# A change to a kernel

A Trainium2 kernel in Tile. Each change is traced through the code before it is run; then its result is given, and at the end why.

## The inputs

From the reference program:

~~~python
D_MODEL = 1024
BATCH = 1
SEQ = 2048
DEPTH = 1
CHUNK = 64
MEM_LEN = 256
FOX_HEADS = 8
FOX_HEAD_DIM = 64
FOX_WIDTH = FOX_HEADS * FOX_HEAD_DIM
POOL_WIDTH = D_MODEL - FOX_WIDTH
POOL_WINDOWS = (2, 4, 8, 16)
POOL_GROUPS = len(POOL_WINDOWS)
POOL_GROUP_DIM = POOL_WIDTH // POOL_GROUPS
IN_COLS = 3 * FOX_WIDTH + POOL_WIDTH + FOX_HEADS
MEM_HEADS = 4
MEM_HEAD_DIM = 128
MEM_WIDTH = MEM_HEADS * MEM_HEAD_DIM
D_FF = ((-(-8 * D_MODEL // 3) + 255) // 256) * 256
Q_BLOCK = 128
EPS = 1e-6
kernel_name = "fox_pool_hybrid_encoder"
_drawn_inputs = setup_inputs
def setup_inputs(seed: int = 0) -> dict:
    key = jax.random.key(seed)
    ks = jax.random.split(key, 24)
    f32 = jnp.float32
    D = D_MODEL
    def nrm(k, shape, fan_in):
        return jax.random.normal(k, shape, f32) * (fan_in ** -0.5)
    def gain(k, shape):
        return 1.0 + 0.05 * jax.random.normal(k, shape, f32)
    return {
        "x": jax.random.normal(ks[0], (BATCH, SEQ, D), f32),
        "mem": jax.random.normal(ks[1], (BATCH, MEM_LEN, D), f32),
        "g_mix": gain(ks[2], (DEPTH, D)),
        "w_in": nrm(ks[3], (DEPTH, D, IN_COLS), D),
        "b_forget": 3.0 + 0.5 * jax.random.normal(ks[4], (DEPTH, FOX_HEADS), f32),
        "g_q_fox": gain(ks[5], (DEPTH, FOX_HEAD_DIM)),
        "g_k_fox": gain(ks[6], (DEPTH, FOX_HEAD_DIM)),
        "w_pool": nrm(ks[7], (DEPTH, POOL_GROUPS, POOL_GROUP_DIM, POOL_GROUP_DIM), POOL_GROUP_DIM),
        "pool_scale": gain(ks[8], (DEPTH, POOL_WIDTH)),
        "w_out": nrm(ks[9], (DEPTH, D, D), D),
        "g_mem_q": gain(ks[10], (DEPTH, D)),
        "g_mem_kv": gain(ks[11], (DEPTH, D)),
        "w_mem_q": nrm(ks[12], (DEPTH, D, MEM_WIDTH), D),
        "w_mem_kv": nrm(ks[13], (DEPTH, D, 2 * MEM_WIDTH), D),
        "g_q_mem": gain(ks[14], (DEPTH, MEM_HEAD_DIM)),
        "g_k_mem": gain(ks[15], (DEPTH, MEM_HEAD_DIM)),
        "w_mem_out": nrm(ks[16], (DEPTH, MEM_WIDTH, D), MEM_WIDTH),
        "g_ffn": gain(ks[17], (DEPTH, D)),
        "w_gate_up": nrm(ks[18], (DEPTH, D, 2 * D_FF), D),
        "w_down": nrm(ks[19], (DEPTH, D_FF, D), D_FF),
    }
def setup_inputs(seed=0):
    import zlib
    import numpy as np
    out = dict(_drawn_inputs(seed))
    spreads = {}
    factors = {'g_q_fox': 6.075,
     'g_k_fox': 5.966,
     'g_mem_q': 8.0,
     'g_mem_kv': 8.0,
     'g_q_mem': 8.0,
     'g_k_mem': 8.0,
     'g_ffn': 8.0}
    for name, (base, spread) in spreads.items():
        noise = np.random.default_rng([zlib.crc32(name.encode()), seed]).standard_normal(out[name].shape)
        drawn = base * np.exp(spread * noise) if base else spread * noise
        out[name] = __import__('jax').numpy.asarray(drawn.astype(out[name].dtype))
    for name, factor in factors.items():
        out[name] = (out[name] * factor).astype(out[name].dtype)
    return out
~~~

## The kernel

This version passes the check below. Parts that the changes do not touch are left out, as marked.

~~~python
from contextlib import ExitStack
import concourse.bass as bass
import concourse.tile as tile
from concourse import mybir
from concourse.masks import make_identity
from concourse._compat import with_exitstack
F32 = mybir.dt.float32
F32R = mybir.dt.float32r
AF = mybir.ActivationFunctionType
ALU = mybir.AluOpType
AX = mybir.AxisListType
PSUM = bass.MemoryType.PSUM
DRAM = bass.MemoryType.DRAM
P = 128
S = 2048
D = 1024
KD = D // P
NT = S // P
# ... lines 19 to 26 left out
FF = 2816
NF = FF // P
EPS = 1e-6
BIG = 3.0e38
# ... lines 31 to 34 left out
def block_kernel(ctx: ExitStack, tc: tile.TileContext, x, xT, memT, cols, rows, w_qkvf, w_p, w_pool, w_out,
                 w_mem_q, w_mem_kv, w_mem_out, w_gu, w_down, g_ffn_row, out):
# ... lines 37 to 39 left out
    act, dve, pool, pe, sp = nc.scalar, nc.vector, nc.gpsimd, nc.tensor, nc.sync
    def opened(stack, name, bufs=1, **kw):
# ... lines 42 to 56 left out
    def rsqrt(outp, ms, inv_n=None):
        if inv_n is not None:
            pool.tensor_scalar(out=ms, in0=ms, scalar1=inv_n, scalar2=EPS, op0=ALU.mult, op1=ALU.add)
# ... lines 60 to 64 left out
    dr = opened(ctx, "dr", space=DRAM)
# ... lines 66 to 82 left out
    def more_constants():
        dve.tensor_copy(identr[:], ident[:])
        dve.tensor_scalar(out=gqf, in0=gqf, scalar1=-(DH ** -0.5), scalar2=None, op0=ALU.mult)
        dve.tensor_scalar(out=gqm[:], in0=gq_mem, scalar1=P ** -0.5, scalar2=None, op0=ALU.mult)
    rstd = cst.tile([P, NT], F32, name="rstd")
    qkT = [[dr.tile([H // 2, P, S], F32, name=f"qkT{n}{c}") for c in "hl"] for n in range(2)]
    vd = dr.tile([H, P, NT, P], F32, name="vd")
    cd = dr.tile([P, P], F32, name="cd")
    ld = [dr.tile([P, 4], F32, name=f"ld{n}") for n in range(4 * H)]
    mkvd = dr.tile([4, P, 1024], F32, name="mkvd")
    catT = [dr.tile([FOXW, 512], F32, name=f"catT{n}") for n in range(4)]
    h1d = [dr.tile([P, D], F32, name=f"h1d{n}") for n in range(NT)]
    h2d = [dr.tile([P, D], F32, name=f"h2d{n}") for n in range(NT)]
    wod = [dr.tile([P, D], F32, name=f"wod{n}") for n in range(NG)]
    wqd = [dr.tile([2, P, MW], F32, name=f"wqd{n}") for n in range(KD)]
    xTk = xT.rearrange("(k p) t -> p k t", p=P)
    B = 256
# ... lines 100 to 108 left out
    class Slots:
        def __init__(self, pl, shape, name, n):
            self.pl, self.shape, self.name = pl, shape, name
            self.free = list(range(n))
        def take(self, dt):
            n = self.free.pop(0)
# ... lines 115 to 117 left out
    def x_load(b, src=xTk, qs=range(4)):
        while len(xlow) > 4:
            xsl.free.append(xlow.pop(0))
        tiles = []
        for q in qs:
            n, raw = xsl.take(F32)
            sp.dma_start(raw[:], src[:, 2 * q:2 * q + 2, b * B:(b + 1) * B])
            tiles.append((n, raw))
        return tiles
    def x_split(tiles, qs=range(4), *after):
        for q in qs:
# ... lines 129 to 133 left out
            xsl.free.append(n)
            xlow.append(m)
            tiles[q] = hi, lo
    def x_part(tiles, k):
        return tuple(t_[:, k % 2] for t_ in tiles[k // 2])
    def x_parts(tiles):
        return tuple(zip(*(x_part(tiles, k) for k in range(KD))))
    def split_gain(hi, lo, raw, gain):
        act.activation(hi, raw, AF.Copy, scale=gain)
        dve.scalar_tensor_tensor(out=lo, in0=raw, scalar=gain, in1=f(hi), op0=ALU.mult, op1=ALU.subtract)
    def split(hi, lo, raw, gain=None, eng=None):
# ... lines 145 to 154 left out
    with ExitStack() as c0:
# ... lines 156 to 162 left out
        def row_stat(i):
            ms = xp.tile([P, 1], F32, tag="ms", name="ms", bufs=2)
            row = xrows.pop(i)[:]
            act.activation(row, row, AF.Square, scale=1.0 / 32.0, accum_out=ms[:])
            rsqrt(rstd[:, i:i + 1], ms[:])
        def mem_square(q, raw):
            sq = zp.tile([P, 4, P], F32, tag="st", name="msq", bufs=4)[:].rearrange("p a c -> p (a c)")
            act.activation(sq, raw.rearrange("p a c -> p (a c)"), AF.Square, scale=1.0 / 32.0)
            msq.append(sq)
# ... lines 172 to 201 left out
        def split_kv(k):
            t_ = slab(k % 3, dt=F32R)
            hi, lo = t_[:, :2 * MW], t_[:, 2 * MW:]
# ... lines 205 to 212 left out
        def split_w_in(k):
# ... lines 214 to 217 left out
            wsl.free.append(n)
# ... lines 219 to 270 left out
        mkv = [t_[:, a] for t_ in mks_ for a in range(2)]
        mkh, mkl = (t_.rearrange("p (h m) -> p h m", h=MH) for t_ in mkv[:2])
        mvh, mvl = (t_.rearrange("p (m c) -> p m c", m=2) for t_ in mkv[2:])
        mks, msk = ([zp.tile([P, MH, P], F32, tag="st", name="mks", bufs=4) for _ in range(2)] for _ in range(2))
        for m in range(2):
            act.activation(mks[m][:].rearrange("p h d -> p (h d)"), kv[m][0][:], AF.Copy, scale=mr[:, m:m + 1])
# ... lines 277 to 280 left out
        def mem_key_norms():
            for m in range(2):
# ... lines 283 to 287 left out
                dve.tensor_tensor(out=mks[m][:], in0=mks[m][:], in1=rk[:].unsqueeze(2).to_broadcast([P, MH, P]),
                                  op=ALU.mult)
# ... lines 290 to 298 left out
        with ExitStack() as c1:
# ... lines 300 to 307 left out
            def scaled(i, zps):
                z = slab(i % 2)
                for n in zps:
                    act.activation(z[:, ZC[n]:ZC[n + 1]], zps[n][:], AF.Copy, scale=rstd[:, i:i + 1])
# ... lines 312 to 321 left out
            def normed_heads(i, z):
# ... lines 323 to 331 left out
                act.activation(qn, z[:, :1024], AF.Square, scale=0.125)
# ... lines 333 to 337 left out
            def gained_heads(z, qn, rq):
                qf = qn.rearrange("p (h d) -> p h d", d=DH)
                qa = qn.rearrange("p (a h d) -> p a h d", a=2, h=H)
                dve.tensor_tensor(out=qf, in0=z[:, :1024].rearrange("p (h d) -> p h d", d=DH),
                                  in1=rq[:].unsqueeze(2).to_broadcast([P, 2 * H, DH]), op=ALU.mult)
                rows_ = slab(2)[:, :1024]
                done = dve.tensor_tensor(out=rows_.rearrange("p (a h d) -> p a h d", a=2, h=H), in0=qa,
                                         in1=gqs[:].unsqueeze(2).to_broadcast([P, 2, H, DH]), op=ALU.mult)
# ... lines 346 to 348 left out
            def to_heads(i, zr, qs):
                rows_, done = zr
                for q in qs:
# ... lines 352 to 357 left out
                    for to, t_ in zip(qkT[q], (hi, lo)):
                        sp.dma_start(to[:, :, i * P:(i + 1) * P].rearrange("e p t -> p e t"), f(t_[:]))
# ... lines 360 to 371 left out
            def load_w_p(k):
                if k < NPRE:
                    raw = zp.tile([P, 4, P], F32, tag="st", name="wpr", bufs=4)
                else:
                    if k == NPRE:
                        wprs.append(xp.tile([P, KD - NPRE, 4, P], F32, tag="xrow", name="wpr", bufs=1))
# ... lines 378 to 382 left out
            def stat_diag(b):
                diag = xp.tile([P, 2, P], F32, tag="xsq", name="diag", bufs=2)[:]
                for j in range(2):
                    dve.tensor_scalar(out=diag[:, j], in0=ident[:], scalar1=rstd[:, 2 * b + j:2 * b + j + 1],
                                      scalar2=None, op0=ALU.mult)
# ... lines 388 to 396 left out
            def columns(b, zs, rb, prev):
                pT = pt.tile([P, NG, HIS + B], F32, tag="pT", name="pT", bufs=2)
                if prev is None:
                    pool.memset(pT[:, :, :HIS], 0.0)
                else:
                    dve.tensor_copy(pT[:, :, :HIS], prev[:, :, B:B + HIS])
                per = NG // len(zs)
                for i, z in enumerate(zs):
                    dve.tensor_tensor(out=pT[:, per * i:per * i + per, HIS:], in0=z[:, :per],
                                      in1=rb.unsqueeze(1).to_broadcast([P, per, B]), op=ALU.mult)
                return pT
            def cumulated():
# ... lines 409 to 415 left out
                dve.scalar_tensor_tensor(out=e[:], in0=mn[:], scalar=2.0, in1=flv, op0=ALU.mult, op1=ALU.subtract)
                act.activation(e[:], e[:], AF.Exp)
                act.activation(e[:], e[:], AF.Ln, bias=ones[:, 0:1], scale=1.0)
# ... lines 419 to 438 left out
            def split_w_mem_q(n, raw):
                hi = zp.tile([P, 4, P], F32, tag="st", name="wqh", bufs=4)[:].rearrange("p a c -> p (a c)")
                split(hi.bitcast(F32R), raw.bitcast(F32R), raw, g_mem_q[:, n:n + 1])
                for a, t_ in enumerate((hi, raw)):
                    sp.dma_start(wqd[n][a], t_)
            NPRE = 6
# ... lines 445 to 447 left out
            for b in range(NB):
                hs, ls = x_parts(xt)
                for j in range(2):
# ... lines 451 to 463 left out
                    else:
# ... lines 465 to 471 left out
                        zps.update(project(i, j, hs, ls, range(1, 4)))
# ... lines 473 to 494 left out
            zs = [zpp.tile([P, 2, B], F32, tag="z", name="zp", bufs=4) for _ in range(NG)]
# ... lines 496 to 512 left out
            for g in range(NG):
                wop_raw.append(pt.tile([P, D], F32, tag="xr", name="wr", bufs=4))
# ... lines 515 to 520 left out
    def load_values(h):
        v = hp.tile([P, NT, P], F32R, tag="v", name="v", bufs=2)
# ... lines 523 to 536 left out
    with xstack:
# ... lines 538 to 557 left out
        def windows(b, pT):
            cur = pT
            mixed = pt.tile([P, NG, B], F32, tag="mixed", name="mixed")
            for st in range(NG):
# ... lines 562 to 564 left out
                dve.tensor_tensor(out=nx[:, st:, lead:], in0=cur[:, st:, lead:],
                                   in1=cur[:, st:, lead - sh:HIS + B - sh], op=ALU.add)
                dve.scalar_tensor_tensor(out=mixed[:, st], in0=nx[:, st, HIS:], scalar=1.0 / (2 * sh),
                                         in1=pT[:, st, HIS:], op0=ALU.mult, op1=ALU.subtract)
                if b == 0:
                    dve.tensor_tensor(out=mixed[:, st, :HIS], in0=nx[:, st, HIS:2 * HIS], in1=pinv[:, st],
                                      op=ALU.mult)
                    dve.tensor_tensor(out=mixed[:, st, :HIS], in0=mixed[:, st, :HIS], in1=pT[:, st, HIS:2 * HIS],
                                      op=ALU.subtract)
                cur = nx
# ... lines 575 to 582 left out
        def out_pool(b, mxh, mxl):
            for j in range(2):
                i = 2 * b + j
                ts = slice(j * P, (j + 1) * P)
                if b < NB - 1:
                    xr = pt.tile([P, D], F32, tag="xr", name="xr", bufs=4)[:]
                    sp.dma_start(xr, x[i * P:(i + 1) * P, :])
                else:
                    xr = x_last[:, j]
                for a in range(2):
# ... lines 593 to 597 left out
                    summed[:] = [dve.tensor_tensor(out=xr[:, as_], in0=ps[:], in1=xr[:, as_], op=ALU.add)]
                (pool if b < NB - 1 else sp).dma_start(h1d[i][:], xr)
        with in_order():
            mixed, mxs, wop = {}, {}, {}
            for n in range(NB + 2):
                if 0 < n < NB:
                    hs, ls = nxt
                    zs = [zpp.tile([P, 2, B], F32, tag="z", name="zp", bufs=4) for _ in range(2)]
# ... lines 606 to 624 left out
                if n == NB:
                    lstack.close()
                    hp = opened(hps, "hp")
                    x_last = hp.tile([P, 2, D], F32, tag="v", name="xr", bufs=2)
# ... lines 629 to 632 left out
                if n - 2 >= 0:
                    out_pool(n - 2, *mxs.pop(n - 2))
                if 0 <= n - 1 < NB:
                    mxs[n - 1] = mixed_parts(mixed.pop(n - 1))
# ... lines 637 to 653 left out
    def load_cat(i):
        c = (wdp.tile([P, NT, P], F32R, tag="wd", name="v", bufs=1) if i == 1 else
             hp.tile([P, NT, P], F32R, tag="v", name="v", bufs=2))
# ... lines 657 to 659 left out
        hi, lo, raw = cats[i][:3]
        dve.tensor_copy(hi, raw)
        sub_hi(lo, raw, hi)
    with ExitStack() as c0:
# ... lines 664 to 670 left out
        def later(n, fn):
            due.append([n, fn])
# ... lines 673 to 678 left out
        def row_tile(b, g, dt):
            n, w_ = f"s{b}g{g}", min(1024, 512 * (b + 1) - 1024 * g)
            t_ = spool.tile([P, 4 * w_ + 2], dt, tag=n, name=n, bufs=1)
            if dt == F32R:
                dve.memset(f(t_[:, 4 * w_:]), 0.0)
            return t_[:, :4 * w_].rearrange("p (q c) -> p q c", q=4)
        masks = {}
        def masked_row(n):
# ... lines 687 to 690 left out
            masks[n] = cm = hp.tile([P, 512], F32, tag="cm", name="cm", bufs=3)
            pool.affine_select(out=cm[:, :w_], in_=heads[h][3][:, 512 * b:512 * b + w_], pattern=[[-1, w_]],
                               compare_op=ALU.is_ge, fill=BIG, base=q * P, channel_multiplier=1)
        def score_items(unit):
            h, b = unit["u"]
            qs, kh, kl, cb, v = unit["head"]
# ... lines 697 to 700 left out
            for q in range(4):
                i = 4 * b + q
                n = (i + 1) * P
                s = [t_[:, q] for t_ in tiles]
                row = 16 * h + 4 * b + q
                cm = masks.pop(row)
                mx = tpool.tile([P, 5], F32, tag="mx", name="mx", bufs=8)
                for c in range(b + 1):
# ... lines 709 to 711 left out
                    for a, kk in enumerate((kh, kl)):
                        pe.matmul(ps[:, :w], lhsT=qs[:, i * P:(i + 1) * P], rhs=kk[:, cs],
                                  start=(a == 0), stop=(a == 1))
                    dve.tensor_tensor_reduce(out=s[c // 2][:, 512 * (c % 2):512 * (c % 2) + w], in0=ps[:, :w], in1=(cm[:, :w] if c == b else cb[:, cs]),
                                             scale=1.0, scalar=BIG, op0=ALU.add, op1=ALU.min, accum_out=mx[:, c:c + 1])
                    if c == b:
# ... lines 718 to 722 left out
                        def expo(s=s, l=l, q=q, ng=ng, n=n, g=0):
                            v_ = s[g][:, :min(1024, n - 1024 * g)]
                            unit["exps"][g].append(act.activation(v_, v_, AF.Exp, bias=ng, scale=-1.0,
# ... lines 726 to 745 left out
        def finish(unit, acc):
# ... lines 747 to 753 left out
            later(SCALE, lambda: scale(unit, fo))
        def scale(unit, fo):
            h, b = unit["u"]
            rows = P if h < H - 1 else DH
            pool.tensor_tensor(out=fo[:rows].rearrange("p (q t) -> p q t", q=4), in0=fo[:rows].rearrange("p (q t) -> p q t", q=4),
                               in1=unit["lb"][:rows].rearrange("p (t q) -> p q t", q=4), op=ALU.mult)
# ... lines 760 to 764 left out
        def value_items(unit):
            h, b = unit["u"]
            v = unit["head"][4]
# ... lines 768 to 770 left out
            state = dict(n=0)
# ... lines 772 to 777 left out
            def step(flush=False):
                for e_ in list(wait):
# ... lines 780 to 783 left out
            for j in range(nk):
# ... lines 785 to 790 left out
                for q in range(q0, 4):
                    t_ = turned(tp[:, q * P:(q + 1) * P], rows[:, q, j % 8 * P:(j % 8 + 1) * P])
                    if j % 8 == 0:
                        needs(t_, exps[q])
# ... lines 795 to 799 left out
                if nchunk[0] % SHARE == 0 and 0 < j < nk - 4 and not (h == H - 1 and b >= 2):
# ... lines 801 to 803 left out
                    pool.tensor_tensor(out=ph[:], in0=pf[:], in1=ones[:, 0:1].to_broadcast([P, 512]), op=ALU.mult)
# ... lines 805 to 808 left out
                wait.append([lag, (j, q0, ph, pl)])
# ... lines 810 to 816 left out
        units = [dict(u=(h, b)) for h in range(H) for b in range(NT // 4)]
        def halves(pl):
            t_ = [slab(n, pl, F32R) for n in range(4)]
            return [(t_[n // 4][:, n % 4 * 512:(n % 4 + 1) * 512], t_[2 + n // 4][:, n % 4 * 512:(n % 4 + 1) * 512])
                        for n in range(8)]
        def load_w_of():
            for n, (hi, lo) in enumerate(halves(hpa)):
# ... lines 824 to 827 left out
        def load_w_q():
            for n, (hi, lo) in enumerate(halves(hpb)):
# ... lines 830 to 833 left out
                if n == KD - 1:
                    last_parts.append(lambda hi=hi, lo=lo, n=n: split(hi, lo, f(lo), g_mem_q[:, n:n + 1]))
        def all_scores():
            for un in units:
# ... lines 838 to 844 left out
                un["head"] = heads[h]
# ... lines 846 to 870 left out
    def viewed(pl, tag, w, eng):
        v_ = pl.tile([P, w + 16], F32R, tag=tag, name=tag, bufs=1)
        eng.memset(f(v_[:, w:]), 0.0)
        return v_[:, :w]
    def turn(bank, src, n, hi, lo, gain=None, after=None):
        for q in range(0, n, 4):
            tp = bank()
            for e_ in range(4):
                if after is None:
                    pe.transpose(tp[:, e_], src[:, q + e_], ident[:])
                else:
                    needs(turned(tp[:, e_], src[:, q + e_]), after)
            if gain is None:
                act.copy(hi(q), tp[:])
                sub_hi(lo(q), tp[:], hi(q))
            else:
                act.activation(hi(q), tp[:], AF.Copy, scale=gain)
                dve.scalar_tensor_tensor(out=lo(q), in0=tp[:], scalar=gain, in1=f(hi(q)), op0=ALU.mult,
                                         op1=ALU.subtract)
    FT = 512
    hTd = [dr.tile([KD, P, FT], F32, name=f"hTd{n}") for n in range(S // FT)]
# ... lines 892 to 898 stand in the diff
    ops = {}
    def slab_op(op):
        n = SLABS.index(op)
        hi, lo = (slab(2 * (n % 2) + c, (hpa, hpb)[n // 2], F32R) for c in range(2))
        ops[op] = [(hi[:, j * FT:(j + 1) * FT], lo[:, j * FT:(j + 1) * FT]) for j in range(4)]
    def token_ops(ps_, j, raw, names, eng=dve):
        x11, x12, x21, x22 = raw
        for n, x_ in enumerate(raw):
            sp.dma_start(x_, hTd[2 * ps_ + n // 2][j + 4 * (n % 2)])
        tt = lambda o, p_, q_, op, e_=dve: e_.tensor_tensor(out=o, in0=p_, in1=q_, op=op)
        def put(nm, v):
            if nm in names:
                split(*ops[nm][j], v)
            elif nm in late_d:
                pool.dma_start(late_d[nm][j][:], v)
        put("x11", x11)
        put("x12", x12)
        put("x22", x22)
        tt(x22, x21, x22, ALU.add)
        tt(x21, x11, x21, ALU.subtract, eng)
        yield
        tt(x11, x22, x11, ALU.subtract)
        put("s2", x11)
        put("s1", x22)
        put("s3", x21)
        tt(x12, x12, x11, ALU.subtract, eng)
        put("s4", x12)
        yield
    LATE = 4
    def turn_normed(i, q, hn, tp, st, after=None):
        for e_ in range(4):
            src = hn[:, e_ * P:(e_ + 1) * P]
            if after is None:
                pe.transpose(tp[:, e_], src, ident[:])
            else:
                needs(turned(tp[:, e_], src), after)
        dve.tensor_tensor(out=st[:], in0=tp[:], in1=gffn[:, q:q + 4].unsqueeze(2).to_broadcast([P, 4, P]), op=ALU.mult)
        pool.dma_start(hTd[i // 4][q:q + 4, :, i % 4 * P:(i % 4 + 1) * P].rearrange("k p t -> p k t"), st[:])
    def raw_in_v(j):
        v = hp.tile([P, 4, FT], F32, tag="v", name="xraw", bufs=2)
        return [v[:, n] for n in range(4)]
    places = []
    def word_pair():
        if not places:
            places.extend(range(8))
        t_ = pair_place(places.pop(0))
        return t_[:, 0], t_[:, 1]
    def weights_raw(t, pl, tag):
        raw = pl.tile([P, KD, 2, P], F32, tag=tag, name="graw", bufs=2 if tag == "v" else 1)
        sp.dma_start(raw[:], w_gu[t].rearrange("p (k a c) -> p k a c", k=KD, a=2))
        return raw
    def weight_steps(raw, w, tie=(), pair=None):
        b = {(kh, a): raw[:, 4 * kh:4 * kh + 4, a] for kh in range(2) for a in range(2)}
        quad = lambda v: v.rearrange("p (k c) -> p k c", k=4)
        sum_ = lambda n: quad(hp.tile([P, FT], F32, tag="cm", name=n, bufs=3)[:])
        def put(nm, v):
            w[nm] = hi, lo = word_pair()
            needs(act.copy(quad(hi), v), *(tie if nm == "t2" else ()))
            sub_hi(quad(lo), v, quad(hi))
        def put_half(v, *names):
            parts = word_pair()
            n = len(names) * B
            hi, lo = (t_[:, :n].rearrange("p (k c) -> p k c", c=P) for t_ in parts)
            act.copy(hi, v)
            sub_hi(lo, v, hi)
            for m, nm in enumerate(names):
                w[nm] = tuple(t_[:, m * B:(m + 1) * B] for t_ in parts)
        sub = lambda o, p_, q_: dve.tensor_tensor(out=o, in0=p_, in1=q_, op=ALU.subtract)
        put("b11", b[0, 0])
        yield
        t1 = sum_("t1")
        sub(t1, b[0, 1], b[0, 0])
        t2 = sum_("t2")
        sub(t2, b[1, 1], t1)
        if pair is None:
            t4 = b[1, 0]
            sub(t4, b[1, 0], t2)
        else:
            t4 = b[0, 0]
            sub(t4, b[1, 0], t2)
            odd = b[1, 0]
            put_half(pair, "h11", "h21")
            both = sum_("ht")
            sub(both[:, :2], odd[:, :2], pair[:, :2])
            sub(both[:, 2:], odd[:, 2:], both[:, :2])
            put_half(both, "ht1", "ht2")
            sub(odd[:, :2], odd[:, 2:], odd[:, :2])
            put_half(odd, "ht3", "h22")
            sub(pair[:, 2:], pair[:, 2:], both[:, 2:])
            put_half(pair[:, 2:], "ht4")
        put("t2", t2)
        yield
        put("t1", t1)
        yield
        sub(b[0, 1], b[1, 1], b[0, 1])
        put("t3", b[0, 1])
        put("t4", t4)
        put("b22", b[1, 1])
        yield
    def weight_ops(raw, tie=(), pair=None):
        w = {}
        for _ in weight_steps(raw, w, tie, pair):
            pass
        return w
    wwp = opened(hps, "wwp")
# ... lines 1004 to 1007 left out
    with ExitStack() as c0:
# ... lines 1009 to 1036 left out
        def query(h1, first=False, row=None):
# ... lines 1038 to 1055 left out
            act.activation(junk, h1[:], AF.Square, scale=1.0 / 32.0, accum_out=ms[:])
# ... lines 1057 to 1061 left out
        def query_norm(r, hTh, hTl):
# ... lines 1063 to 1067 left out
            act.activation(mqt[:, :MW], ps[:], AF.Copy, scale=r[:])
            sq = hp.tile([P, MH, P], F32, tag="cm", name="mqsq", bufs=3)
# ... lines 1070 to 1074 left out
            done = pool.tensor_tensor(out=mq, in0=mq, in1=r4[:].unsqueeze(2).to_broadcast([P, MH, P]), op=ALU.mult)
# ... lines 1076 to 1081 left out
        def softmax(i, mqh, mql, late):
# ... lines 1083 to 1090 left out
            for h in range(MH):
                act.activation(pm[:, h], sc[:, h], AF.Exp, bias=ng[:, h:h + 1], scale=1.0, accum_out=l4[:, h:h + 1])
            dve.reciprocal(l4[:], l4[:])
            eng = dve if late else pool
            done = eng.tensor_tensor(out=pm, in0=pm, in1=l4[:].unsqueeze(2).to_broadcast([P, MH, MEM]), op=ALU.mult)
# ... lines 1096 to 1102 left out
        def mem_values(pTh, pTl):
            moh, mol = (pair_place(n)[:].rearrange("p a (h t) -> p (a h) t", t=B) for n in (5, 6))
            for h2 in range(2):
                mo = bigp.tile([P, 2, B], F32, tag="mo", name="mops", bufs=2)
                for e_ in range(2):
                    h = 2 * h2 + e_
# ... lines 1109 to 1111 left out
                act.copy(moh[:, 2 * h2:2 * h2 + 2], mo[:])
                sub_hi(mol[:, 2 * h2:2 * h2 + 2], mo[:], moh[:, 2 * h2:2 * h2 + 2])
            return moh, mol
        def mem_out(i, h1, mo, a):
# ... lines 1116 to 1122 left out
            if a == 1:
                pool.dma_start(h2d[i][:], h1[:])
# ... lines 1125 to 1130 left out
                act.activation(hn, h1[:], AF.Square, scale=1.0 / 32.0, accum_out=ms[:])
                r = tk.tile([P, 1], F32, tag="fr", name="fr", bufs=2)
                rsqrt(r[:], ms[:])
                done = act.activation(hn, h1[:], AF.Copy, scale=r[:])
                hns[i] = (hn, None) if last else (viewed(ptp, f"pm{i % 2}", D, pool), done)
        hns = {}
        def ffn_turn(i):
            hn, after = hns.pop(i)
            own = h1p.tile([P, KD, P], F32, tag="h1", name="hst", bufs=6) if i == NT - 5 else None
            for q in range(0, KD, 4):
                turn_normed(i, q, hn[:, q * P:(q + 4) * P], bigp.tile([P, 4, P], F32, tag="tp", name="tp2", bufs=2),
                            own[:, q:q + 4] if own is not None else hp.tile([P, 4, P], F32, tag="cm", name="hst", bufs=3),
# ... lines 1143 to 1147 left out
        tokens = lambda n: [next(todo, None) for _ in range(n)]
        with in_order(EN.SP):
# ... lines 1150 to 1160 left out
            mkh, mkl = (t_.rearrange("p (h m) -> p h m", h=MH) for t_ in mkv[:2])
            mvh, mvl = (t_.rearrange("p (m c) -> p m c", m=2) for t_ in mkv[2:])
            wm = {}
            for n in range(NT + 1):
                if n < NT:
                    mqd[n] = query_norm(*qd.pop(n))
                if n - 5 in hns and n < NT:
                    ffn_turn(n - 5)
                ahead = n < 4
                i = n + 2 if ahead else n + 1
                if i < NT and i not in h1s:
                    load_tile(i)
                    if not ahead:
# ... lines 1174 to 1178 left out
                elif n < 4:
                    for h in range(2 * n - 4, 2 * n - 2):
                        for a in range(2):
                            wm[h, a] = hi, lo = [w4.tile([P, 512], F32R, name=f"wm{h}{a}{c}") for c in "hl"]
                            raw = hp.tile([P, 512], F32, tag="cm", name="wmr", bufs=3)
# ... lines 1184 to 1186 left out
                if i % 2 == 1 and 0 <= i < NT:
                    mod[i // 2] = mem_values(*pts.pop(i // 2))
# ... lines 1189 to 1191 left out
                if n == NT:
                    head_raw = weights_raw(0, wdp, "wd")
# ... lines 1194 to 1196 left out
                if 0 <= i < NT:
                    pmd[i] = softmax(i, *qtd.pop(i), i >= NT - 3)
                i = n - 2
                if 0 <= i < NT:
                    if i % 2 == 0:
                        pts[i // 2] = [ptp.tile([P, MH, 2, B], F32R, tag=t, name=t, bufs=1) for t in ("pTh", "pTl")]
                    weights_tm(*pmd.pop(i), *pts[i // 2], i % 2)
# ... lines 1204 to 1206 left out
                if ahead:
# ... lines 1208 to 1212 left out
                if ahead:
                    out_fox(n + 2, 1)
                elif i < NT:
                    mem_out(i, h1s.pop(i), mod[i // 2], 1)
                if n < NT:
                    qtd[n] = query_t(*mqd.pop(n))
                if n >= NT - 1:
                    tokens(1)
            out_mem = lambda i, a: mem_out(i, h1s[i], mod[i // 2], a)
            out_mem(NT - 3, 0)
            tokens(1)
            weights_tm(*pmd.pop(NT - 1), *pts[NT // 2 - 1], 1)
            out_mem(NT - 3, 1)
            mod[NT // 2 - 1] = mem_values(*pts.pop(NT // 2 - 1))
            ffn_turn(NT - 5)
            tokens(1)
            places.extend((0, 1, 2, 3, 4, 5, 6, 7))
            head = {}
            head_steps = weight_steps(head_raw, head)
            for i in range(NT - 2, NT):
                for a in range(2):
                    out_mem(i, a)
                    next(head_steps)
    with hps, ExitStack() as c0:
# ... lines 1237 to 1251 stand in the diff
        def put_late(op):
            for j in range(4):
                hi, lo = ops[op][j]
                needs(act.copy(hi, late_raw[op][j]), *(emptied[:1] if op == "x22" else ()))
                sub_hi(lo, late_raw[op][j], hi)
        quarters = {}
        def quarter_ops(raws, *after):
            wide = [(wdp.tile([P, 4, FT], F32R, tag="wd", name="x12q", bufs=1) if n == 0 else
                     fb.tile([P, 4, FT], F32R, tag=f"x12q{n}", name=f"x12q{n}", bufs=1))[:] for n in range(3)]
            first_ = fb.tile([P, 4, B], F32R, tag="x12f", name="x12f", bufs=1)[:]
            tt = lambda o, p_, q_, op: dve.tensor_tensor(out=o, in0=p_, in1=q_, op=op)
            def put(t_, j, v):
                needs(act.copy(t_[:, j], v), *after)
                sub_hi(t_[:, 2 + j], v, t_[:, j])
            for j in range(2):
                r0, r1 = raws[j], raws[j + 2]
                put(first_, j, r0[:, :B])
                put(wide[0], j, r1)
                tt(r1[:, B:], r0[:, B:], r1[:, B:], ALU.add)
                tt(r0[:, B:], r0[:, :B], r0[:, B:], ALU.subtract)
                tt(r0[:, :B], r1[:, B:], r0[:, :B], ALU.subtract)
                tt(r1[:, :B], r1[:, :B], r0[:, :B], ALU.subtract)
                put(wide[1], j, r1)
                put(wide[2], j, r0)
            part = lambda t_, c: [(t_[:, j, c:c + B], t_[:, 2 + j, c:c + B]) for j in range(2)]
# ... lines 1277 to 1317 stand in the diff
            for j in range(4):
                cs = slice(j * P, (j + 1) * P)
                mm3(ps, (wop[0][:, cs], wop[1][:, cs]), ops_now[xop][j], first and j == 0, j == 3, not first)
        def quarter(ps, wop, xop, first):
            for j in range(2):
                cs = slice(j * P, (j + 1) * P)
                mm3(ps, (wop[0][:, cs], wop[1][:, cs]), quarters[xop][j], first and j == 0, j == 1, not first)
        def gate_up(ps_, between, follow, head, turned=0):
# ... lines 1326 to 1350 stand in the diff
                    next(follow)
                if odd:
                    u, c0, c1 = bank(7)[:, :B], bank(3 * ((t + 1 + turned) % 2) + 2), c[:, B:]
                    s0 = prev["s1"]
                    quarter(u, w["h11"], "a11", True)
                    quarter(c1, w["ht1"], "s1", True)
                    quarter(c0[:, :B], w["h21"], "a12", True)
                    add(s0[:, :B], u)
                    add(s1[:, B:], c1)
# ... lines 1360 to 1368 stand in the diff
                        act_sums(ps_, k, blocks, ("s1", "s2"))
                if odd:
                    quarter(u, w["ht2"], "s2", False)
                    quarter(c1, w["h22"], "s4", False)
                    add(s1[:, :B], u)
                    add(s1[:, :B], c1)
                elif not cur:
                    next(follow)
                if prev:
                    product(prev["b"], prev["w"]["b22"], "s4", False)
                    add(prev["s2"], prev["b"])
                if odd:
                    quarter(u, w["ht3"], "s3", False)
                    quarter(c0[:, B:], w["ht4"], "a22", True)
                    add(s0[:, B:], u)
                    add(s1[:, B:], u)
                    add(s0, c0)
                    for s_ in (s0, s1):
                        act.activation(s_, s_, AF.Silu)
                if prev:
                    dve.tensor_tensor(out=prev["s2"], in0=prev["s2"], in1=prev["s1"], op=ALU.mult)
                    blocks["a12" if last else "a11"] = prev["s2"]
                    pool.dma_start(actd[prev["t"]][2 * ps_][:], prev["s2"])
                    act_sums(ps_, k, blocks, ("s4",) if last else ("s3",))
                if cur:
# ... lines 1394 to 1406 stand in the diff
        def down(ps_, between):
# ... lines 1408 to 1414 stand in the diff
                        (as_("s3"), ws("t3"), X, False, "22"), (as_("s4"), wd(1, 1), Y, False, "12"),
                        (ad(1, 1), ws("t4"), X, False, "21"))
            outs = {}
            step, raw = 0, None
            for n, (xs, wsrc, banks, begins, to) in enumerate(products):
                ps = [bank(m) for m in banks] if begins else held[banks]
                if begins:
                    held = {**(held if n else {}), banks: ps}
                last = n == len(products) - 1
                place = lambda j: (slice((4 * (2 * ps_ + int(to[0]) - 1) + j) * P, (4 * (2 * ps_ + int(to[0]) - 1) + j + 1) * P),
                                   slice((int(to[1]) - 1) * FT, int(to[1]) * FT))
                def part(j, k, x, w):
# ... lines 1427 to 1433 stand in the diff
                def take(j, fresh):
                    o = outs[to][j]
                    dve.tensor_tensor(out=o, in0=ps[j], in1=o, op=ALU.add)
                    if not fresh or to == "21":
                        rows_, cs = place(j)
                        pool.dma_start(out[rows_, cs], o)
                def halves_out(j):
                    o = outs[to][j]
                    rows_, cs = place(j)
                    more = bank(Y[0])[:, :FT // 2]
                    for c, to_ in ((0, ps[j][:, :FT // 2]), (FT // 2, more)):
                        part_ = slice(c, c + FT // 2)
                        for k, (x, w) in kept.items():
                            mm3(to_, (x[0][:, j * P:(j + 1) * P], x[1][:, j * P:(j + 1) * P]),
                                (w[0][:, part_], w[1][:, part_]), c > 0 and k == NK - TAIL, k == NK - 1, c == 0)
                        if c == 0:
                            dve.tensor_tensor(out=o, in0=ps[j], in1=o, op=ALU.add)
                        else:
                            dve.tensor_tensor(out=o[:, part_], in0=more, in1=o[:, part_], op=ALU.add)
                        sp.dma_start(out[rows_, cs.start + c:cs.start + c + FT // 2], o[:, part_])
                fresh = to not in outs
                kept = {}
                for k in range(NK):
                    for job in between.get(step, ()):
                        job()
                    if step % 2 == 0:
                        raw = hp.tile([P, 4, FT], F32, tag="v", name="draw", bufs=2)
# ... lines 1461 to 1466 left out
                    if fresh and k == NK - 3:
                        outs[to] = [residual(j) for j in range(4)]
                    if last and k >= NK - TAIL:
# ... lines 1470 to 1474 left out
                    if not last or k < NK - 1:
                        yield
                for j in range(4):
                    if ps_ == 1 and last and j == 3:
                        halves_out(j)
                        break
                    for k, (x, w) in kept.items():
                        part(j, k, x, w)
                    take(j, fresh)
            yield
        TAIL = 3
        with in_order(EN.SP):
            for op in ("x12", "x22"):
                load_late(op)
            late_ops()
            turns = {}
            def last_op():
                load_late("s4")
                put_late("s4")
            early = {(0, 2): [lambda: quarter_ops(late_raw["x12"], *emptied[:1])], (0, 3): [lambda: put_late("x22")],
                     (1, 1): [last_op]}
# ... lines 1496 to 1505 stand in the diff
                        slab_op(op)
                    late_ops()
                raw = wdp.tile([P, 4, FT], F32, tag="wd", name="xraw", bufs=1)
# ... lines 1509 to 1515 stand in the diff
            for ps_ in range(2):
# ... lines 1517 to 1523 stand in the diff
                    pass
def _laid_out(inp):
    import numpy as np
    a = {k: np.asarray(v) for k, v in inp.items()}
    col = lambda v, n: v.reshape(n, P).T
    pinv = np.zeros((NG, 16), np.float32)
    for g in range(NG):
        w = 2 << g
        pinv[g] = np.float32(1.0) / np.minimum(np.arange(16) + 1, w).astype(np.float32)
    w_in = a["w_in"][0]
    gu = a["w_gate_up"][0].reshape(KD, P, 2, NF, P)
    wd = a["w_down"][0]
    cols = [col(a["g_mix"][0], 8), col(a["g_mem_q"][0], 8), col(a["g_mem_kv"][0], 8),
            col(a["pool_scale"][0], 4), col(a["g_q_mem"][0], 1), col(a["g_k_mem"][0], 1), np.zeros((P, 2), np.float32)]
    rows = [a["g_q_fox"][0], a["g_k_fox"][0], a["b_forget"][0], pinv.reshape(-1)]
    arr = {
        "x": a["x"][0], "xT": a["x"][0].T, "memT": a["mem"][0].T,
        "cols": np.concatenate(cols, axis=1), "rows": np.concatenate(rows),
        "w_qkvf": np.concatenate([w_in[:, :3 * FOXW], w_in[:, 3 * FOXW + POOLW:]], axis=1),
        "w_p": w_in[:, 3 * FOXW:3 * FOXW + POOLW],
        "w_pool": a["w_pool"][0], "w_out": a["w_out"][0], "w_mem_q": a["w_mem_q"][0],
        "w_mem_kv": a["w_mem_kv"][0], "w_mem_out": a["w_mem_out"][0],
        "w_gu": gu.transpose(3, 1, 0, 2, 4).reshape(NF, P, KD * 2 * P),
        "w_down": wd.reshape(FF, 2, 512).transpose(1, 0, 2),
# ... lines 1548 to 1550 left out
def kernel(**inputs):
# ... lines 1552 to 1555 left out
    for name, a in _laid_out(inputs).items():
        arrays[f"in_{name}_dram"] = a
        args.append(nc.dram_tensor(f"in_{name}_dram", a.shape, mybir.dt.from_np(a.dtype), kind="ExternalInput").ap())
    args.append(nc.dram_tensor("out_0_dram", (S, D), F32, kind="ExternalOutput").ap())
# ... lines 1560 to 1563 left out
~~~

## The check

Each version is built for the chip and then run in the instruction-level simulator with its race detector on. The run must end, and the outputs must be finite and agree with the reference within bounds. A version can fail by a data race, a semaphore race, a deadlock, NaN or inf, wrong values, a read of memory that it has not written, or a refusal by the build. The simulator fills memory that was never written with NaN and refuses most reads of bytes that still belong to an earlier tile. Tile gives a tile its slot at its first write; tiles of one tag take their slots in the order in which the code first writes them, while other ready work may be reordered; a deadlock over slots is found when the kernel is built.

## Change 1, to the kernel above

~~~diff
--- before.py
+++ after.py
@@ -892,7 +892,8 @@
     actd = [[dr.tile([P, FT], F32, name=f"act{t}b{n}") for n in range(S // FT)] for t in range(NF)]
     SLABS = ("x11", "s3", "s2", "s1")
     NK = NF // 2
-    wsum = [{f"t{n}": dr.tile([P, FT], F32, name=f"wt{n}k{k}") for n in range(1, 5)} for k in range(NK)]
+    wsum = [dr.tile([P, 4, FT], F32, name=f"wt{k}") for k in range(NK)]
+    WSUM = ("t1", "t3", "t4", "t2")
     act_sum = [[{f"s{n}": dr.tile([P, FT], F32, name=f"as{n}k{k}p{p_}") for n in range(1, 5)} for k in range(NK)]
                for p_ in range(2)]
     late_d = {"s4": [dr.tile([P, FT], F32, name=f"s4d{j}") for j in range(4)]}
@@ -1237,15 +1238,26 @@
         fb = opened(c0, "ffb")
         fps = opened(c0, "fps", space=PSUM)
         last_pair.append(fb)
-        temp = lambda n: fb.tile([P, FT], F32, tag="t", name=n, bufs=12)[:]
+        SETS = dict(s1=[0, 1], s2=[2, 3, 4], s3=[5, 6], sum=[7, 8], h2=[9], x22=[3, 4, 6, 9], o=list(range(8)))
+        def temp(name, kind):
+            SETS[kind].append(SETS[kind].pop(0))
+            n = SETS[kind][-1]
+            return fb.tile([P, FT], F32, tag=f"t{n}", name=name, bufs=1)[:]
+        def wide_temp(name):
+            return fb.tile([P, 2 * FT], F32, tag="tw", name=name, bufs=1)[:]
         bank = lambda n: fps.tile([P, FT], F32, tag=f"bk{n}", name=f"bk{n}", bufs=1)[:]
         OPS = ("x11", "s2", "s1", "s3", "s4", "x22")
         def late_ops():
             for op in ("s4", "x22"):
                 ops[op] = [tuple(fb.tile([P, FT], F32R, tag=f"{op}{c}{j}", name=f"{op}{c}{j}", bufs=1)[:]
                                  for c in "hl") for j in range(4)]
+        def raws_of(op):
+            if op == "x22":
+                return [temp("xr", "x22") for _ in range(4)]
+            t_ = wide_temp("xr")
+            return [t_[:, :FT], t_[:, FT:], temp("xr", "sum"), temp("xr", "sum")]
         def load_late(op):
-            late_raw[op] = [temp("xr") for _ in range(4)]
+            late_raw[op] = raws_of(op)
             for j in range(4):
                 sp.dma_start(late_raw[op][j], late_d[op][j][:] if op == "s4" else hTd[int(op == "x22")][j + 4])
         emptied, copied = [], []
@@ -1277,41 +1289,51 @@
             quarters.update(a11=part(first_, 0), a12=part(wide[0], 0), a22=part(wide[0], B), s4=part(wide[1], 0),
                             s1=part(wide[1], B), s2=part(wide[2], 0), s3=part(wide[2], B))
         late_raw = {}
+        def late_half(i, a):
+            hv = temp("h2", "h2")
+            sp.dma_start(hv, h2d[i][:, a * FT:(a + 1) * FT])
+            return hv
         def late_tile(i):
-            halves = [temp("h2") for _ in range(2)]
             ms = fb.tile([P, 2], F32, tag="fms", name="fms", bufs=2)
-            for a, hv in enumerate(halves):
-                sp.dma_start(hv, h2d[i][:, a * FT:(a + 1) * FT])
+            for a in range(2):
+                hv = late_half(i, a)
                 act.activation(bank(6), hv, AF.Square, scale=1.0 / 32.0, accum_out=ms[:, a:a + 1])
             pool.tensor_tensor(out=ms[:, 0:1], in0=ms[:, 0:1], in1=ms[:, 1:2], op=ALU.add)
             r = fb.tile([P, 1], F32, tag="fr", name="fr", bufs=2)
             rsqrt(r[:], ms[:, 0:1])
-            for hv in halves:
-                act.activation(hv, hv, AF.Copy, scale=r[:])
+            scaled_ = lambda v: act.activation(v, v, AF.Copy, scale=r[:])
+            half = [hv]
+            scaled_(hv)
             def turn_(a):
-                turn_normed(i, 4 * a, halves[a], bank(6).rearrange("p (k t) -> p k t", k=4),
-                            fb.tile([P, 4, P], F32, tag="t", name="hst", bufs=12))
+                turn_normed(i, 4 * a, half.pop(), bank(6).rearrange("p (k t) -> p k t", k=4),
+                            hp.tile([P, 4, P], F32, tag="cm", name="hst", bufs=3))
+                if a:
+                    half.append(late_half(i, 0))
+                    scaled_(half[0])
             return turn_
-        def down_sums(k):
-            b11, b12, b21, b22 = down_raw.pop(k)
+        down_raw = {}
+        def load_down(n):
+            k, c = divmod(n, 2)
+            down_raw[n] = raw = wide_temp("wdr").rearrange("p (n c) -> p n c", n=4)
+            for m in range(2):
+                sp.dma_start(raw[:, 2 * m:2 * m + 2], w_down[:, (2 * k + m) * P:(2 * k + m + 1) * P,
+                                                             c * B:(c + 1) * B].rearrange("a p c -> p a c"))
+        def down_sums(n):
+            k, c = divmod(n, 2)
+            raw = down_raw.pop(n)
+            b11, b12, b21, b22 = (raw[:, m] for m in range(4))
             sub = lambda o, p_, q_: dve.tensor_tensor(out=o, in0=p_, in1=q_, op=ALU.subtract)
             sub(b11, b12, b11)
             sub(b12, b22, b12)
             sub(b22, b22, b11)
             sub(b21, b21, b22)
-            for nm, v in (("t1", b11), ("t3", b12), ("t2", b22), ("t4", b21)):
-                pool.dma_start(wsum[k][nm][:], v)
-        down_raw = {}
-        def load_down(k):
-            down_raw[k] = [temp("wdr") for _ in range(4)]
-            for n, t_ in enumerate(down_raw[k]):
-                sp.dma_start(t_, w_down[n % 2, (2 * k + n // 2) * P:(2 * k + n // 2 + 1) * P, :])
+            pool.dma_start(wsum[k][:, :, c * B:(c + 1) * B], raw)
         def act_sums(ps_, k, blocks, names):
             to = lambda nm: act_sum[ps_][k][nm]
             for nm in names:
                 p_, q_, op = dict(s3=("a11", "a21", ALU.subtract), s1=("a21", "a22", ALU.add),
                                   s2=("s1", "a11", ALU.subtract), s4=("a12", "s2", ALU.subtract))[nm]
-                blocks[nm] = temp(nm)
+                blocks[nm] = temp(nm, "sum")
                 pool.tensor_tensor(out=blocks[nm], in0=blocks[p_], in1=blocks[q_], op=op)
                 pool.dma_start(to(nm)[:], blocks[nm])
         def product(ps, wop, xop, first):
@@ -1326,25 +1348,26 @@
             prev = None
             blocks = {}
             add = lambda o, ps: dve.tensor_tensor(out=o, in0=ps, in1=o, op=ALU.add)
+            def load_weights(t):
+                raw, pair = weights_raw(t, hp, "v"), None
+                if t % 2:
+                    pair = fb.tile([P, 4, P], F32, tag="pair", name="pair", bufs=1)[:]
+                    sp.dma_start(pair, w_gu[t - 1].rearrange("p (k a c) -> p k a c", k=KD, a=2)[:, 4:, 0])
+                return raw, pair
+            ahead = None if head else load_weights(0)
             for t in range(NF + 1):
                 cur = None
                 odd = t % 2 == 1 and t < NF
                 jobs = lambda n: [job() for job in between.get((t, n), ())]
                 if t < NF:
                     jobs(0)
-                    if t == 0 and head:
-                        w = head
-                    else:
-                        raw, pair = weights_raw(t, hp, "v"), None
-                        if odd:
-                            pair = fb.tile([P, 4, P], F32, tag="pair", name="pair", bufs=1)[:]
-                            sp.dma_start(pair, w_gu[t - 1].rearrange("p (k a c) -> p k a c", k=KD, a=2)[:, 4:, 0])
-                        w = weight_ops(raw, copied[4:5] if t == 5 else (), pair)
+                    now, ahead = ahead, load_weights(t + 1) if t + 1 < NF else None
+                    w = weight_ops(now[0], copied[4:5] if t == 5 else (), now[1]) if now else head
                     jobs(1)
                     a, b, c = (bank(3 * ((t + turned) % 2) + n) for n in range(3))
                     cur = dict(t=t, w=w, a=a, b=b)
                     product(a, w["b11"], "x11", True)
-                    s1 = cur["s1"] = temp("s1")
+                    s1 = cur["s1"] = temp("s1", "s1")
                     emptied.append(act.copy(s1, a))
                     jobs(2)
                 else:
@@ -1360,9 +1383,8 @@
                 if prev:
                     k, last = divmod(prev["t"], 2)
                     product(prev["a"], prev["w"]["t4"], "x22", False)
-                    g1 = temp("g1")
-                    act.activation(g1, prev["a"], AF.Silu)
-                    dve.tensor_tensor(out=prev["s3"], in0=prev["s3"], in1=g1, op=ALU.mult)
+                    act.activation(prev["a"], prev["a"], AF.Silu)
+                    dve.tensor_tensor(out=prev["s3"], in0=prev["a"], in1=prev["s3"], op=ALU.mult)
                     blocks["a22" if last else "a21"] = prev["s3"]
                     pool.dma_start(actd[prev["t"]][2 * ps_ + 1][:], prev["s3"])
                     if last:
@@ -1394,13 +1416,13 @@
                     if not prev:
                         product(b, w["t1"], "s1", True)
                     product(a, w["t2"], "s2", False)
-                    cur["s2"] = temp("s2")
+                    cur["s2"] = temp("s2", "s2")
                     copied.append(act.copy(cur["s2"], a))
                     jobs(3)
                     if prev:
                         product(b, w["t1"], "s1", True)
                     product(a, w["t3"], "s3", False)
-                    cur["s3"] = temp("s3")
+                    cur["s3"] = temp("s3", "s3")
                     act.copy(cur["s3"], a)
                     dve.tensor_tensor(out=cur["s3"], in0=b, in1=cur["s3"], op=ALU.add)
                 prev = cur
@@ -1408,7 +1430,7 @@
             X, Y = ((0, 1, 2, 6), (3, 4, 5, 7))[::1 if ps_ == 0 else -1]
             wd = lambda a, odd: lambda k: w_down[a, (2 * k + odd) * P:(2 * k + odd + 1) * P, :]
             ad = lambda half, odd: lambda k: actd[2 * k + odd][2 * ps_ + half][:]
-            ws = lambda nm: lambda k: wsum[k][nm][:]
+            ws = lambda nm: lambda k: wsum[k][:, WSUM.index(nm)]
             as_ = lambda nm: lambda k: act_sum[ps_][k][nm][:]
             products = ((ad(0, 0), wd(0, 0), X, True, "11"), (ad(0, 1), wd(0, 1), Y, True, "11"),
                         (as_("s2"), ws("t2"), X, False, "12"), (as_("s1"), ws("t1"), Y, True, "22"),
@@ -1427,7 +1449,7 @@
                     mm3(ps[j], (x[0][:, j * P:(j + 1) * P], x[1][:, j * P:(j + 1) * P]), w,
                         begins and k == 0, k == NK - 1, not begins)
                 def residual(j):
-                    o = temp("o")
+                    o = temp("o", "o")
                     rows_, cs = place(j)
                     sp.dma_start(o, h2d[rows_.start // P][:, cs])
                     return o
@@ -1496,10 +1518,10 @@
             for n in range(LATE):
                 early[4 + 2 * n, 1] = [lambda n=n: turns.update({n: late_tile(NT - LATE + n)})]
                 for a in range(2):
-                    early.setdefault((5 + 2 * n + a, 1 - a), []).append(lambda n=n, a=a: turns[n](a))
-            for k in range(NK - 1):
-                early.setdefault((2 * k + 2, 3), []).append(lambda k=k: load_down(k))
-                early.setdefault((2 * k + 3, 1), []).append(lambda k=k: down_sums(k))
+                    early.setdefault((6 + 2 * n - a, a), []).append(lambda n=n, a=a: turns[n](a))
+            for n in range(2 * NK - 2):
+                early.setdefault((n + 1, 3), []).append(lambda n=n: load_down(n))
+                early.setdefault((n + 2, 1), []).append(lambda n=n: down_sums(n))
             def next_ops(j):
                 if j == 0:
                     for op in SLABS:
@@ -1509,7 +1531,7 @@
                 for _ in token_ops(1, j, [raw[:, n] for n in range(4)], OPS):
                     pass
             def next_quarters():
-                raws = [temp("xr") for _ in range(4)]
+                raws = raws_of("x12")
                 for j in range(4):
                     sp.dma_start(raws[j], hTd[2][j + 4])
                 quarter_ops(raws)
@@ -1517,7 +1539,9 @@
                 ops_now = dict(ops)
                 between = {20 + 14 * j: [lambda j=j: next_ops(j)] for j in range(4)}
                 between[68] = [next_quarters]
-                between.update({2: [lambda: load_down(NK - 1)], 5: [lambda: down_sums(NK - 1)]})
+                for n in range(2):
+                    between.update({2 + 4 * n: [lambda n=n: load_down(2 * NK - 2 + n)],
+                                    5 + 4 * n: [lambda n=n: down_sums(2 * NK - 2 + n)]})
                 after = down(ps_, {} if ps_ else between)
                 gate_up(ps_, early if ps_ == 0 else {}, after, head if ps_ == 0 else None, ps_)
                 for _ in after:
~~~

### Trace

1. The diff, hunk by hunk.
- `wsum` becomes one DRAM tile `[P, 4, FT]` per k; `WSUM` orders t1, t3, t4, t2.
- Tag `t` with 12 buffers gives way to tags `t0`..`t9`, chosen by `SETS`, and `tw`, each with one buffer.
- `raws_of` builds the raws for x12, s4 and x22.
- `late_tile` uses one h2 slot and reloads half 0; `hst` moves to `hp` tag `cm`.
- `load_down` and `down_sums` work on column halves.
- `load_weights(t + 1)` is issued one trip ahead (`hp` tag `v`, `fb` tag `pair`).
- Silu runs in place on PSUM `prev["a"]`, and `g1` disappears.
- `temp` gains kinds, `ws` gains a new index, and the `early` and `between` keys change.

2. Space. The old tag held 12 × 2048 = 24576 bytes per partition. The new tags hold 10 × 2048 + 4096 = 24576 bytes, so `fb` does not grow. `hst` is `[P, 4, P]` F32, 2048 bytes, which is the size already used for `cm` with `bufs=3`.

3. Rotation. `SETS[kind].append(SETS[kind].pop(0))` followed by `[-1]` returns the old head, so s1 gives 0, 1, 0 and so on. With one buffer per tag, a new tile's first write must follow every traced access of the old one. The question for each set is whether it does.

4. Start-up. x12 takes `tw`, 7, 8; x22 takes 3, 4, 6, 9. At t=0, s1 takes 0. Job (0,2) consumes x12. s2 takes 2, then job (0,3) consumes x22, then s3 takes 5. At t=1, job (1,1) loads s4 into `tw`, 7, 8, all already consumed, and copies it out at once. Next s1 takes 1, s2 takes 3 and s3 takes 6. Slots 3 and 6 were read last at (0,3), so no old reader follows a new writer.

5. s1. Tile s1(t) is last read at trip t+1 in `in1=prev["s1"]`. Its slot returns at t+2. Clear.

6. s2. For even t, s2(t) becomes a11, read by sum s3 at t+1 and by sum s2 at t+2. Three slots mean reuse at t+3. For odd t, s2(t) becomes a12, whose last read is sum s4 at t+1. Clear.

7. s3 has only two slots and is the tightest of these. s3(0) is a21, read at trip 2 by `act_sums(ps_, k, blocks, ("s1", "s2"))`. s3(2) takes the same slot at trip 2 in `cur["s3"] = temp("s3", "s3")`, in the closing `if cur:` part, which stands after the `act_sums` call. The reader is traced first, and the trip at t=20 has the same shape.

8. sum, slots 7 and 8. Per pair: s3→7, s1→8, s2→7, s4→8. s2 reads s1 (8) and a11 and writes 7; the old s3 there is only read by its DMA. s4 reads a12 and s2 (7) and writes 8, where s1 was last read by s2 and its DMA. The next s3 overwrites 7 after s4 read it. Four takes per pair keep the phase.

9. h2, slot 9. `late_tile` loads half 0, squares it, loads half 1, squares and scales it. The keys `(6 + 2 * n - a, a)` give a=1 at (5+2n, 1) and a=0 at (6+2n, 0). The a=1 call pops half 1, transposes it, then reloads and scales half 0 with the same `r`. The a=0 call pops that. The next `late_tile` is at (6+2n, 1), after (6+2n, 0). For n=3 the last turn is at (12,0). The `fr` buffers number two, and only one spans trips. Column base `4 * a` matches the half.

10. `cm`. Could `hst` upset t1, t2 and `both`, which fill all three buffers? `weight_ops` runs its generator to the end before jobs(1), and jobs(0) stands before it. No sum tile is therefore pending when `hst` is written.

11. `tw`. `load_down(n)` is at (n+1,3) and `down_sums(n)` at (n+2,1), so each tile is drained before the next load at (n+2,3). n=19 ends at (21,1). Then n=20 and 21 use steps 2/5 and 6/9 of `down`; none of these keys meets 20, 34, 48, 62 or 68. Product 2, the first reader of `wsum`, starts at step 22.

12. Layout. `raw[:, 2m:2m+2]` receives a=0,1 for row block 2k+m, giving b11, b12, b21, b22 at 0..3, the old order. The subtractions leave t1, t3, t4, t2 there, equal to `WSUM`. Halves c=0,1 cover columns 0..511. Source and destination of each load are both `[P, 2, 256]`, and the partition dimension leads on the SBUF side.

13. Ahead loading. For ps_=0, t=0: `now` is None, `ahead` is weights 1, `w = head`. At t=21 `ahead` is None. For ps_=1 weights 0 are loaded first. At most raws t and t+1 live in `v`, which has two buffers; the slot for t+1 was last read in `weight_ops` of t-1. `pair` for t+1 follows the last read of pair t-1. Does `draw`, also in `v`, interleave? It starts with `next(follow)`. One of the two shown calls is under `elif not cur`; the condition of the call before `if odd` is left out, though the final trip is where `cur` is None. By t=NF all weight raws are consumed.

14. SP is kept in order, so an SP load could block a later load that its own release needs. In steps 4 to 13 every release comes from instructions traced earlier, whose inputs were loaded by earlier SP entries. No cycle appears.

15. o. Products with NK=11 take 11 steps each. "11"→0-3, "12"→4-7, "22"→0-3 after "11" leaves in product 1, "21"→4-7 at step 74 after "12" leaves in product 5 (ends with step 65). `next_quarters` at step 68 takes `tw`, 7, 8. Slot 7 is shared, but lies between the end of "12" at 65 and "21" at 74, and `quarter_ops(raws)` consumes it at once. Sixteen takes restore the rotation.

16. Silu in place. ScalarE may read PSUM and write it with 4-byte data, as the Trainium skill's PSUM page states. The multiply has one PSUM input and one SBUF input. No shown line reads `prev["a"]` later, and its bank is next begun with start=True. At t=NF, ps_=0, X is banks 0, 1, 2, 6 while prev holds 3, 4, 5; for ps_=1 the two swap with 7 in place of 6. Both accesses go through one tile, so ACT then DVE is ordered. The `emptied` and `copied` indices are unchanged because `g1` never entered them.

17. Weighing. No fault was found. The riskiest new access is slot 7, shared by `sum` and `o` at step 68, closed by the `take` of "12" before product 6 and by `k == NK - 3` for "21". The two-slot s3 is next, closed by the order of `act_sums` before the closing `if cur:`. The forecast is a pass, with some risk left in the omitted lines of `down`.

Verdict before the run: it passes the check (chance of passing: 88 in 100).

### Result

The version passed the check. It also gave the right result on a Trainium2 chip.

## Why change 1 passed

A near version deadlocked:

~~~text
DeadlockException: Deadlock detected!
Tile s1_15102 (needed by I-15103, InstTensorCopy from kernel.py::1371) is waiting for a slot of tag 't0' of pool 'ffb' (bufs=1); all of that tag's slots are held by xr_15059.
Tile ww4_15211 (needed by I-15212, InstTensorCopy from kernel.py::957) is waiting for a slot of tag 'ww4' (without tag= or offset=, a tile's tag is its name) of pool 'wwp' (bufs=1); all of that tag's slots are held by ww4_15032.
Tile ww7_15221 (needed by I-15222, InstTensorCopy from kernel.py::957) is waiting for a slot of tag 'ww7' (without tag= or offset=, a tile's tag is its name) of pool 'ffb' (bufs=1); all of that tag's slots are held by ww7_15191.
[cut]
~~~

From that version to this one:

~~~diff
--- before.py
+++ after.py
@@ -1239,5 +1239,5 @@
         fps = opened(c0, "fps", space=PSUM)
         last_pair.append(fb)
-        SETS = dict(s1=[0, 1], s2=[2, 3, 4], s3=[5, 6], sum=[7, 8], h2=[9], o=list(range(8)))
+        SETS = dict(s1=[0, 1], s2=[2, 3, 4], s3=[5, 6], sum=[7, 8], h2=[9], x22=[3, 4, 6, 9], o=list(range(8)))
         def temp(name, kind):
             SETS[kind].append(SETS[kind].pop(0))
@@ -1254,5 +1254,5 @@
         def raws_of(op):
             if op == "x22":
-                return [temp("xr", "o") for _ in range(4)]
+                return [temp("xr", "x22") for _ in range(4)]
             t_ = wide_temp("xr")
             return [t_[:, :FT], t_[:, FT:], temp("xr", "sum"), temp("xr", "sum")]
~~~

The tightest place is the first trip. `load_late("x22")` fills four raw tiles before `gate_up` starts, and they are read only by `put_late("x22")` at job (0, 3). Its copies into `hi` are tied by `needs(..., *(emptied[:1] if op == "x22" else ()))`, and `emptied[0]` is `act.copy(s1, a)` of trip 0. That copy needs slot `t0`, the head of `s1=[0, 1]`.

With `x22=[3, 4, 6, 9]` the raws avoid 0, and also 2 and 5, which s2 and s3 take on trip 0. Slots 3 and 6 are first wanted at trip 1, 4 at trip 2 and 9 at (4, 1), all after (0, 3).

The near version used `temp("xr", "o")`, giving slots 0 to 3. Its message names that pair: `s1_15102` waits for `t0`, held by `xr_15059`. The raw is read only in `put_late`, by a copy tied behind the s1 copy and by the `sub_hi` that takes that copy's `hi`, which closes the cycle. The `ww4` and `ww7` lines are likely knock-on waits. Tile found this while building, so no program existed. The deciding rule, that a one-buffer slot needs its old readers finished first, comes from the message; the tie comes from the code.

The trace in hindsight. The forecast was right. Step 4 decided it: it put x22 in 3, 4, 6, 9 and s1(0) in 0, with the x22 reader at (0, 3). It did not mention the `emptied[:1]` tie that makes an overlap on slot 0 fatal, and step 14 ruled out a cycle without it. Step 13 has one false remark: the condition of the `next(follow)` before `if odd` is not left out. The hunk that covers lines 1326 to 1350 ends with the `else:` of `if t < NF:`, and the call stands directly under it, so it runs only at t=NF, as the step supposed. Recounted: 24576 bytes both ways, 22 half loads, product 2 from step 22, "21" residuals at step 74, last reader of "12" ending with step 65. The build settles that no slot deadlock exists; the chip run settles that in-place Silu on PSUM gave the right result here.

To carry over. When a shared pool tag is split into single-buffer tags, list for each tile loaded early the first instruction that wants its slot, and check that no reader of the old tile depends on that instruction, explicit `needs` ties included.
